# A change to a kernel

A Trainium2 kernel in raw Bass. Each change is traced through the code before it is run; then its result is given, and at the end why.

## The inputs

From the reference program:

~~~python
D_MODEL = 1024
BATCH = 1
SEQ = 256
DEPTH = 2
GRID_W = 64
CTX_LEN = 256
HEAD_DIM = 64
EPS = 1e-6
NEG = -1e30
FOURIER_WIDTH = D_MODEL // 2
FOURIER_GROUPS = 4
FOURIER_GROUP_CH = FOURIER_WIDTH // FOURIER_GROUPS
WIN_Q_HEADS = (D_MODEL // 2) // HEAD_DIM
WIN_KV_HEADS = 2
WIN_RADIUS = 128
WIN_BLOCK = 128
EV_IN_WIDTH = FOURIER_WIDTH + (WIN_Q_HEADS + 2 * WIN_KV_HEADS) * HEAD_DIM
EV_OUT_WIDTH = FOURIER_WIDTH + WIN_Q_HEADS * HEAD_DIM
NA_HEADS = D_MODEL // HEAD_DIM
NA_KH = 8
NA_KW = 16
ROPE_THETA = 10000.0
ROPE_FREQS = HEAD_DIM // 4
D_FF = ((8 * D_MODEL // 3 + 255) // 256) * 256
N_EVEN = (DEPTH + 1) // 2
N_ODD = DEPTH // 2
DEPTH_2 = 1
N_META = 16
D_HY = 512
HY_GROUPS = 8
HY_SHORT = 3
HY_EMB = 33
HY_BANDS = (HY_EMB - 1) // 2
HY_FFN = 64
HY_TARGET = 1e-2
HY_DECAY_HI = 0.3
HY_DECAY_LO = 1.5
D_RG = 1024
RG_HEADS = 8
RG_HEAD_DIM = D_RG // RG_HEADS
RG_CONV = 4
RG_C = 8.0
PEER_HEADS = 8
N_KEYS = 128
N_EXPERTS = N_KEYS * N_KEYS
D_KEY = 256
def setup_inputs(seed=0):
    out = dict(first_inputs(seed))
    for name, value in second_inputs(seed + 1).items():
        if name != "x":
            out[name + "_2"] = value
    return out
def setup_inputs(seed=0):
    import zlib
    import numpy as np
    out = dict(_drawn_inputs(seed))
    spreads = {}
    factors = {'norm1_g': 5.924,
     'norm2_g': 3.662,
     'ev_q_norm': 8.0,
     'ev_k_norm': 8.0,
     'ev_sink': 8.0,
     'od_q_norm': 8.0,
     'od_k_norm': 8.0,
     'od_rel_bias': 8.0,
     'g_final_2': 24.985,
     'b_gate_2': 54.832,
     'hy_freq_2': 37.477,
     'rg_gate_b_2': 200.0,
     'g_ffn_2': 200.0,
     'meta_2': 8.0,
     'g_mix_2': 8.0,
     'hy_conv_b_2': 8.0,
     'hy_w1_2': 2.699,
     'hy_b1_2': 2.699,
     'hy_w2_2': 2.814,
     'hy_b2_2': 3.702,
     'hy_w3_2': 2.704,
     'hy_b3_2': 3.581,
     'rg_conv_b_2': 64.0,
     'rg_gate_w_2': 18.192,
     'rg_lambda_2': 60.672}
    for name, (base, spread) in spreads.items():
        noise = np.random.default_rng([zlib.crc32(name.encode()), seed]).standard_normal(out[name].shape)
        drawn = base * np.exp(spread * noise) if base else spread * noise
        out[name] = __import__('jax').numpy.asarray(drawn.astype(out[name].dtype))
    for name, factor in factors.items():
        out[name] = (out[name] * factor).astype(out[name].dtype)
    return out
~~~

## The kernel

This version passes the check below. Parts that the changes do not touch are left out, as marked.

~~~python
from contextlib import ExitStack
import numpy as np
import concourse.bass as bass
from concourse import mybir
F32 = mybir.dt.float32
F32R = mybir.dt.float32r
U32 = mybir.dt.uint32
ALU = mybir.AluOpType
ACT = mybir.ActivationFunctionType
AX = mybir.AxisListType.X
P = 128
D = 1024
DC = D // P
L = 256
C = 256
T = L + C
# ... lines 17 to 23 left out
LT = META + L
# ... lines 25 to 31 left out
KEYS = 128
PH = 8
TOPK = 16
RING = 6
PARTS = 3
# ... lines 37 to 42 stand in the diff
          ("hy_out", 4), ("w_out2", 8), ("wq", 16), ("peer", 2 * KEYS)]
SLOT = {}
_at = 0
for _n, _c in STREAM:
    SLOT[_n] = _at
    _at += _c
NSLOTS = _at
SPLIT = ("ev_in", "ffn_gu0", "ffn_d0", "od_in", "ffn_gu1", "ffn_d1", "peer")
ORD = {}
# ... lines 52 to 59 left out
TILES = [("ev_in", 10), ("ev_out", 8), ("ffn_gu0", 2 * FC), ("ffn_d0", 8), ("od_in", 24), ("od_out", 8),
# ... lines 61 to 70 left out
PAR = {}
_at = 0
for _n, _c in PARAMS:
    PAR[_n] = _at
# ... lines 75 to 81 left out
R0 = 26624
SQ10, R10 = 24576, 25600
# ... lines 84 to 117 left out
Y0 = 0
GF0 = 2048
FS0 = 3072
Q0, S0, S20, TS0, TI0, TIF0 = 0, 6144, 10240, 14336, 14848, 15360
CD0, CD20, CS0, CI0 = 15872, 19968, 24064, 24320
# ... lines 123 to 129 stand in the diff
    SM[_n] = _at
    _at += _c
NSM = _at
PAR0 = SMALL0 + NSM
# ... lines 134 to 145 stand in the diff
        ring = ctx.enter_context(nc.sbuf_tensor("weight_ring", [P, RING * 1024], F32))
        with nc.sbuf_tensor("main_zone", [P, TAIL0], F32) as main_zone:
            with nc.sbuf_tensor("tail_zone", [P, SMALL0 - TAIL0], F32) as tail_zone:
                pass
        with nc.sbuf_tensor("residual_place", [P, H0], F32):
            with nc.sbuf_tensor("act_parts", [P, 2 * DC * T], F32R) as act_parts:
                with nc.sbuf_tensor("ffn_hidden_parts", [P, 2 * FC * T], F32R) as ffn_hidden_parts:
                    with nc.sbuf_tensor("first_w_parts", [P, PARTS * 2 * 1024], F32R) as first_w_parts:
                        pass
        ctx.enter_context(nc.sbuf_tensor("gates_place", [P, TAIL0], F32))
        n2_parts = ctx.enter_context(nc.sbuf_tensor("n2_parts", [P, 2 * DC * L], F32R))
        w_parts = ctx.enter_context(nc.sbuf_tensor("w_parts", [P, PARTS * 2 * 1024], F32R))
# ... lines 158 to 160 left out
        fwp = first_w_parts[:, :].rearrange("p (r h n) -> p r h n", r=PARTS, h=2)
        n2p = n2_parts[:, :].rearrange("p (h c n) -> p h c n", h=2, c=DC)
        wp = w_parts[:, :].rearrange("p (r h n) -> p r h n", r=PARTS, h=2)
        ap_ = a_parts[:, :].rearrange("p (r h n) -> p r h n", r=3, h=2)
        bank = [ctx.enter_context(nc.psum_tensor(f"bank{i}", [P, 512], F32)) for i in range(8)]
        def sem(name):
            return ctx.enter_context(nc.semaphore(name))
        def view(at, *dims, parts=P):
            n = int(np.prod(dims))
            if at >= SMALL0:
                v = small_zone[0:parts, at - SMALL0:at - SMALL0 + n]
            elif at >= TAIL0:
                assert at + n <= SMALL0
                v = tail_zone[0:parts, at - TAIL0:at - TAIL0 + n]
            else:
                assert at + n <= TAIL0
                v = main_zone[0:parts, at:at + n]
            if len(dims) == 2:
                return v.rearrange("p (a b) -> p a b", a=dims[0])
            if len(dims) == 3:
                return v.rearrange("p (a b c) -> p a b c", a=dims[0], b=dims[1])
            if len(dims) == 4:
                return v.rearrange("p (a b c d) -> p a b c d", a=dims[0], b=dims[1], c=dims[2])
            return v
        def small(name):
            return view(SMALL0 + SM[name], dict(SMALLS)[name])
        def par(name, i, parts=P):
            return view(PAR0 + PAR[name] + i, 1, parts=parts)
        ident, ones, block64, perm, iota = (small(n) for n in ("ident", "ones", "block", "perm", "iota"))
        landed = [sem(f"weights_landed{r}") for r in range(RING)]
        blocks_used = sem("weight_blocks_used")
        params_in = sem("params_in")
        x_in = sem("x_in")
        even_in = sem("even_tables_in")
        bias_in = sem("bias_in")
        hyena_in = sem("hyena_tables_in")
# ... lines 197 to 202 stand in the diff
        squares_ready = sem("squares_ready")
        sumsq_ready = sem("sumsq_ready")
        var_ready = sem("var_ready")
        std_ready = sem("std_ready")
        scaled_ready = sem("scaled_ready")
# ... lines 208 to 216 left out
        ada_rows = sem("ada_rows_ready")
        ada_rows_copied = sem("ada_rows_copied")
# ... lines 219 to 239 left out
        o_copied = sem("attention_out_copied")
# ... lines 241 to 301 left out
        H = view(H0, DC, T)
        HR = view(HR0, DC, LT)
        N2 = view(N20, DC, L)
        raw = view(P0, DC, T)
        gate_act = view(COS0, 2, T)
        TERMS = ((0, 0), (0, 1), (1, 0))
# ... lines 308 to 314 stand in the diff
            dict(src=X, n=T, out=H, sq=view(SQ0, DC, T), layer=0, which=1),
            dict(src=X, n=T, out=H, sq=view(H0, DC, T), layer=1, which=0),
            dict(src=X[:, :, 0:L], n=L, out=H[:, :, 0:L], sq=view(SQ0, DC, L), layer=1, which=1),
            dict(src=HR, n=LT, out=view(N0, DC, LT), sq=view(SQB0, DC, LT), gain="gmix"),
            dict(src=HR[:, :, META:LT], n=L, out=N2, sq=view(SQB0, DC, L), gain="gffn"),
        ]
        BEFORE = {1: "ev_out", 2: "ffn_d0", 3: "od_out", 5: "w_out2"}
# ... lines 322 to 326 left out
        V = [view(R0, 4, 1, P), view(V10, 4, 8, P)]
# ... lines 328 to 334 left out
        stat = view(ST0, 4, 2 * UNITS)
        QKN = [5, 16]
        CHUNKS = [[(4 + j, T, j // 4, SQ0 + j * T, R0 + j * T) for j in range(5)],
                  [(j, [L, T][j // 8], 2 + j // 8, SQ10 + j % 2 * T, R10 + j % 2 * T) for j in range(16)]]
        def units(l):
            for pair in range(ATT[l]["pairs"]):
                for qt in range(ATT[l]["qt"]):
                    for half in range(2):
                        yield pair, qt, half
# ... lines 344 to 347 left out
        block = ctx.enter_context(nc.Block())
        @block.sync
        def _(sp):
            def load(s):
                sp.dma_start(ring[:, (s % RING) * 1024:(s % RING + 1) * 1024], t["stream"][s, :, :]).then_inc(landed[s % RING], 16)
            for s in range(RING):
                load(s)
            def release(s):
                split, n, name, i = KIND[s - RING]
# ... lines 357 to 363 stand in the diff
            s = RING
            while s < NSLOTS:
                sem_, v = release(s)
                run = 1
                while s + run < NSLOTS and release(s + run) == (sem_, v + run):
# ... lines 369 to 385 left out
        @block.tensor
        def _(pe):
            def weights(s, i=None):
                v = 16 * (s // RING + 1)
                pe.wait_ge(landed[s % RING], v if i is None else i * 16 + v)
                return ring[:, (s % RING) * 1024:(s % RING + 1) * 1024].rearrange("p (k m) -> p k m", k=8)
            def bank_of(n, i=None):
                if n >= LB:
                    pe.wait_ge(tile_free, n - LB + 1 if i is None else i * RING + (n - LB + 1))
                return bank[n % LB]
            def project(name, count, rhs, w, start=0, until=None, normed_by=None):
                s0, n0 = SLOT[name], TILE[name]
                def tile(j, i=None):
                    wb = weights(s0 + j, i)
                    o = bank_of(n0 + j, i)
                    for k in range(DC):
                        if j == 0 and normed_by is not None:
                            pe.wait_ge(normed, DC * normed_by + k + 1)
                        mm = pe.matmul(o[:, 0:w], wb[:, k, :], rhs[:, k, :], start=(k == 0), stop=(k == DC - 1))
                        if k == 0:
                            mm.then_inc(blocks_used, 1)
# ... lines 407 to 421 left out
            def packed(name, tiles, chunks, rhs, w):
                for m in range(tiles):
                    o = bank_of(TILE[name] + m)
                    for k in range(chunks):
                        b = m * chunks + k
                        if b % 8 == 0:
                            wb = weights(SLOT[name] + b // 8)
                        mm = pe.matmul(o[:, 0:w], wb[:, b % 8, :], rhs(m, k), start=(k == 0), stop=(k == chunks - 1))
# ... lines 430 to 446 stand in the diff
                mm = pe.matmul(bank[6][:, 0:d["n"]], ones, d["sq"][:, c, :], start=(c == 0), stop=(c == DC - 1))
                if c == DC - 1:
                    mm.then_inc(sumsq_ready, 1)
# ... lines 450 to 458 stand in the diff
            def fourier():
                pr = projections[0]
                chan = view(DFTE0, 2 * P)
                toks = view(DFTE0 + 256, 2, 2, L)
                pe.wait_ge(even_in, 16 * 4)
                evacuated(pe, "ev_in", 10)
# ... lines 465 to 499 left out
            def rotate(j):
# ... lines 501 to 503 left out
                pe.matmul(bank[2 + j % 2][:, 0:T], perm, projections[0][:, CHUNKS[0][j][0], :],
                          start=True, stop=True).then_inc(rot_ready, 1)
            def v_turn(l, j):
                c0, done = [(9, 0), (16, 1)][l]
                evacuated(pe, ["ev_in", "od_in"][l], c0 + j + 1)
                if done + j >= 2:
                    pe.wait_ge(vt_copied, done + j - 1)
                for kt in range(4):
                    mm = pe.transpose(bank[6 + (done + j) % 2][:, kt * P:(kt + 1) * P],
                                      projections[l][:, c0 + j, kt * P:(kt + 1) * P], ident)
                mm.then_inc(vt_ready, 1)
            def attention(l):
# ... lines 516 to 520 left out
                def scores(i):
                    pair, qt, half = us[i]
                    h = slice(64 * half, 64 * half + 64)
# ... lines 524 to 530 left out
                def turn(i):
# ... lines 532 to 534 left out
                    for kt in range(4):
                        mm = pe.transpose(bank[2 + i % 2][:, kt * P:(kt + 1) * P],
                                          att_e[:, i % 2, kt * P:(kt + 1) * P], ident)
                    mm.then_inc(pt_ready, 1)
                def values(i):
                    pair, qt, half = us[i]
# ... lines 541 to 547 left out
                for i in range(UNITS + 3):
                    if i < UNITS:
                        scores(i)
                        n = len(fill[l])
                        for f in fill[l][i * n // UNITS:(i + 1) * n // UNITS]:
                            ada(*f)
# ... lines 554 to 558 left out
            def split_block(n, i=None):
                pe.wait_ge(w_lo, n + 1 if i is None else i * RING + (n + 1))
                return fwp[:, n % PARTS].rearrange("p h (k m) -> p h k m", k=DC)
            def split_tile(name, j, w, k_norm, i=None):
                wb = split_block(ORD[name] + j, i)
                o = bank_of(TILE[name] + j, i)
                for k in range(DC):
                    if j == 0:
                        pe.wait_ge(normed, DC * k_norm + k + 1)
                    for n, (hw, hx) in enumerate(TERMS):
                        mm = pe.matmul(o[:, 0:w], wb[:, hw, k, :], fin[:, hx, k, 0:w],
# ... lines 570 to 581 left out
            def down(l, w):
                evacuated(pe, f"ffn_gu{l}", 2 * FC)
                name = f"ffn_d{l}"
                for m in range(DC):
                    o = bank_of(TILE[name] + m)
                    for k in range(FC):
                        b = m * FC + k
                        if b % 8 == 0:
                            wb = split_block(ORD[name] + b // 8)
                        for n, (hw, hx) in enumerate(TERMS):
                            mm = pe.matmul(o[:, 0:w], wb[:, hw, b % 8, :], fhid[:, hx, k, 0:w],
                                           start=(k == 0 and n == 0), stop=(k == FC - 1 and n == 2))
                            if b % 8 == 0 and n == 0:
                                mm.then_inc(parts_begun, 1)
                    mm.then_inc(tile_ready, 1)
                    if l == 0 and m >= 1:
                        square_sum(2, m - 1)
                if l == 0:
# ... lines 600 to 620 stand in the diff
                    qk_sum(0, j - 5)
# ... lines 622 to 628 stand in the diff
                split_tile("od_in", j, T, 2)
                if 1 <= j <= 16:
                    qk_sum(1, j - 1)
# ... lines 632 to 638 stand in the diff
            pe.wait_ge(normed, DC * 5)
            n0 = view(N0, DC, LT)
            z = view(FILT0, LT, parts=EMB)
            w1 = view(FILT0 + LT, HF, parts=EMB)
            w2 = view(FILT0 + LT + HF, HF, parts=HF)
            w3 = view(FILT0 + LT + 2 * HF, 2 * HY, parts=HF + 1)
# ... lines 645 to 647 left out
            def rg_gates(d):
                pe.wait_ge(xc_ready, d + 1)
                name = f"rg_gate{d}"
                for m in range(16):
                    o = bank_of(TILE[name] + m)
                    if m % 8 == 0:
                        wb = weights(SLOT[name] + m // 8)
                    xc = view(XC0, RC, LT)[:, m % 8, :]
                    for h in range(2):
                        a, b = h * LT // 2, (h + 1) * LT // 2
                        mm = pe.matmul(o[:, a:b], wb[:, m % 8, :], xc[:, a:b], start=True, stop=True)
                        if h == 0 and m % 8 == 0:
                            mm.then_inc(blocks_used, 1)
# ... lines 661 to 698 left out
            for tt in range(3):
                if tt >= 1:
                    pe.wait_ge(ut_copied, tt)
                for c in range(HC):
                    mm = pe.transpose(bank[6 + tt % 2][0:TTW[tt], c * P:(c + 1) * P],
                                      vx[:, c, tt * P:tt * P + TTW[tt]], ident)
# ... lines 705 to 721 left out
            project_and_sum("w_out2", view(MG0, DC, L), L, 5)
# ... lines 723 to 741 left out
            for n, at in enumerate((E1F0, E2F0, GV0)):
                for tt in range(QT):
                    mm = pe.transpose(bank[4 + n][:, tt * P:(tt + 1) * P], view(at, QT, P)[:, tt, :], ident)
# ... lines 745 to 747 left out
            for n in range(4):
                for j in range(4):
                    c, tt = (n % 2) * 4 + j, n // 2
                    mm = pe.matmul(acc[n][:, j * P:(j + 1) * P], HR[:, c, META + tt * P:META + (tt + 1) * P], ident,
# ... lines 752 to 754 left out
            def gate_tokens(i=None):
                def at(v, per):
                    return v if i is None else i * per + v
                for g in range(4):
                    pe.wait_ge(oh1, at(4 * g + 4, 16))
                    pe.wait_ge(oh2, at(g // 2 + 1, 2))
                    if g % 2:
                        pe.wait_ge(oh2_pool, at(g // 2 + 1, 2))
                    if i is not None:
                        pe.wait_ge(gate_copied, at(g - 3, 4))
# ... lines 765 to 774 left out
            def up(e, b, i=None):
                pe.wait_ge(w_lo, B + b + 1 if i is None else i * RING + (B + b + 1))
                w = wp[:, (B + b) % PARTS].rearrange("p h (k m) -> p h k m", k=DC)
# ... lines 778 to 784 left out
            def spread(e, b, i=None, last=False):
                pe.wait_ge(ea_ready, e + 1 if i is None else i * 3 + (e + 1))
                pe.wait_ge(w_lo, B + b + 1 if i is None else i * RING + (B + b + 1))
                for n in range(4):
                    for m, (ha, hw) in enumerate(TERMS):
                        mm = pe.matmul(acc[n][:, :], ap_[:, e % 3, ha, (n // 2) * P:(n // 2 + 1) * P],
                                       wp[:, (B + b) % PARTS, hw, (n % 2) * 512:(n % 2 + 1) * 512], start=False,
# ... lines 792 to 807 left out
        @block.scalar
        def _(act):
            links = [0]
            def link(ins):
                links[0] += 1
                ins.then_inc(act_chain, 1)
                act.wait_ge(act_chain, links[0])
# ... lines 815 to 820 stand in the diff
                    if k == 0:
                        act.wait_ge(x_in, 32)
                    else:
                        act.wait_ge(x_ready, 1)
# ... lines 825 to 836 stand in the diff
                    return
                for c in range(DC):
                    act.wait_ge(scaled_ready, DC * k + c + 1)
                    for a, b, s in halves(d["n"]):
                        shift = MOD[:, d["layer"], 24 * d["which"] + c, s:s + 1]
# ... lines 842 to 846 left out
            def project_in(l, name, j, first):
                if j == 0:
                    high(name, PARTS - 1)
                b = tile(name, j)
                if first <= j < first + QKN[l]:
                    c, w, g, sq_at, r_at = CHUNKS[l][j - first]
# ... lines 853 to 855 left out
                act.activation(projections[l][:, j, :], b[:, :], ACT.Copy).then_inc(tile_free, 1)
                if j + PARTS < dict(TILES)[name]:
                    high(name, j + PARTS)
# ... lines 859 to 863 left out
            def v_copy(l, j):
# ... lines 865 to 868 left out
                act.activation(V[l][:, :, j, :], bank[6 + (done + j) % 2][:, :].rearrange("p (k n) -> p k n", k=4),
                               ACT.Copy).then_inc(vt_copied, 1)
            def attention(l):
                u0 = l * UNITS
                for i in range(UNITS + 2):
# ... lines 874 to 881 left out
                    if 0 <= j < UNITS:
# ... lines 883 to 885 left out
                        act.activation(att_pt[:, j % 2], bank[2 + j % 2][:, :].rearrange("p (k n) -> p k n", k=4),
                                       ACT.Copy).then_inc(pt_copied, 1)
            def high(name, b, i=None, parts=None):
                s, n = SLOT[name] + b, ORD[name] + b
                v = 16 * (s // RING + 1)
                act.wait_ge(landed[s % RING], v if i is None else i * 16 + v)
                if n >= PARTS:
                    act.wait_ge(parts_begun, n - PARTS + 2 if i is None else i * RING + (n - PARTS + 2))
                parts = fwp if parts is None else parts
                act.activation(parts[:, n % PARTS, 0, :], ring[:, (s % RING) * 1024:(s % RING + 1) * 1024],
                               ACT.Copy).then_inc(w_hi, 1)
            def ffn(l, w):
                name = f"ffn_gu{l}"
                high(name, PARTS - 1)
                for m in range(FC):
# ... lines 901 to 903 left out
                    act.activation(gate_act[:, m % 2, 0:w], b[:, 0:w], ACT.Silu).then_inc(silu_ready, 1)
                    for b in (2 * m + 3, 2 * m + 4):
                        if b < 2 * FC:
                            high(name, b)
                done = 0
                for m in range(DC):
                    until = down_blocks(m)
                    for b in range(done, until):
                        high(f"ffn_d{l}", b)
                    done = until
                    if l == 0:
                        if m == DC - 1:
                            for b in range(PARTS - 1):
                                high("od_in", b)
                        square(2, m)
            def before_ffn(l):
                for c in range(DC):
                    if c == DC - 1:
                        for b in range(PARTS - 1):
# ... lines 923 to 929 stand in the diff
                if j >= 6:
                    qk_root(0, j - 6)
            qk_root(0, 4)
            for u in range(9):
                if u < 8:
                    act.wait_ge(f1_ready, u + 1)
                    if u >= 2:
                        act.wait_ge(f2_ready, u - 1)
                    act.activation(view(SQ0 + 4096 + 512 * (u % 2), 512), bank[4 + u % 2][:, :], ACT.Copy).then_inc(f1_copied, 1)
                if u >= 1:
                    v = u - 1
                    act.wait_ge(f2_ready, v + 1)
# ... lines 942 to 947 stand in the diff
            norm(2)
            for j in range(24):
                project_in(1, "od_in", j, 0)
                if 2 <= j < 18:
                    qk_root(1, j - 2)
# ... lines 953 to 958 stand in the diff
            norm(4)
            XC, RG, IG, TG = (view(a, RC, LT) for a in (XC0, RG0, IG0, TG0))
            hid = view(HID0, 4, LT)
            ut, uf, kf = view(UT0, 3, HY), view(UF0, 2, 3, HY), view(KF0, 2, 3, HY)
            def split2(a, b):
                for j in range(a, b):
                    name, first = [("w_in2a", 0), ("w_in2b", 16), ("w_in2c", 28)][(j >= 16) + (j >= 28)]
                    p = tile(name, j - first)[:, 0:LT]
                    if j < 8:
                        last = act.activation(PR[:, 12 + j, :], p, ACT.Copy)
                    elif j < 16:
                        last = act.activation(PR[:, 12 + j, :], p, ACT.Gelu_apprx_tanh)
                    elif j < 28:
                        last = act.activation(PR[:, j - 16, :], p, ACT.Copy)
# ... lines 973 to 992 left out
            def dft_copy(n):
# ... lines 994 to 996 left out
                act.activation([uf, kf][kind // 2][:, kind % 2, f, :], bank[4 + k % 2][:, :], ACT.Copy).then_inc(dft_copied, 1)
# ... lines 998 to 1020 left out
            for m in range(DC):
                p = tile("rg_out", m)
                act.activation(MG[:, m, :], p[:, 0:L], ACT.Copy).then_inc(tile_free, 1)
            for tt in range(3):
                act.wait_ge(ut_ready, tt + 1)
                act.activation(ut[0:TTW[tt], tt, :], bank[6 + tt % 2][0:TTW[tt], :], ACT.Copy).then_inc(ut_copied, 1)
# ... lines 1027 to 1034 left out
            def key_scores(g):
                for tt in range(QT):
                    n = QT * g + tt
                    act.wait_ge(ks_ready, n + 1)
                    act.activation(s[:, tt, g, :], bank[4 + n % 2][:, :], ACT.Copy).then_inc(ks_copied, 1)
            for j in range(16):
                b = tile("wq", j)
                last = act.activation(q[:, j, :], b[:, 0:L], ACT.Copy)
# ... lines 1043 to 1049 left out
            for n, at in enumerate((E1T0, E2T0, GT0)):
                act.wait_ge(picks_t, n + 1)
                act.activation(view(at, L), bank[4 + n][:, 0:L], ACT.Copy).then_inc(picks_copied, 1)
            gates = view(0, KEYS, L)
            act.wait_ge(n2_split, 1)
            with act.Fori(0, L // 16) as i:
                for g in range(4):
                    act.wait_ge(gate_psum, i * 4 + (g + 1))
                    act.activation(gates[:, :, bass.ds(i * 16 + 4 * g, 4)].rearrange("p e t -> p t e"),
                                   bank[g][:, :].rearrange("p (t e) -> p t e", t=4), ACT.Copy).then_inc(gate_copied, 1)
            act.wait_ge(gate_copied, L // 4)
            s0 = SLOT["peer"]
            def gelu(e, i=None):
                act.wait_ge(eu_ready, e + 1 if i is None else i * 3 + (e + 1))
                b = bank[e % 3][:, 0:L]
                act.activation(b, b, ACT.Gelu_apprx_tanh).then_inc(gelu_ready, 1)
            high("peer", 0, None, wp)
            for e in range(3):
                high("peer", 2 * e + 1, None, wp)
                gelu(e)
                high("peer", 2 * e + 2, None, wp)
            with act.Fori(1, KEYS // 3) as i:
                for e in range(3):
                    high("peer", 2 * e + 1, i, wp)
                    gelu(e, i)
                    high("peer", 2 * e + 2, i, wp)
            e = KEYS // 3 * 3
            high("peer", 2 * e + 1, None, wp)
            gelu(e)
            high("peer", 2 * e + 2, None, wp)
            gelu(e + 1)
            high("peer", 2 * KEYS - 1, None, wp)
# ... lines 1082 to 1087 left out
        @block.vector
        def _(dve):
# ... lines 1090 to 1094 left out
            def ts(o, a, s1, s2, op0, op1=None):
                if op1 is None:
                    return dve.tensor_scalar(o, a, s1, None, op0)
                return dve.tensor_scalar(o, a, s1, s2, op0, op1)
            def stt(o, a, s, b, op0, op1):
                return dve.scalar_tensor_tensor(out=o, in0=a, scalar=s, in1=b, op0=op0, op1=op1)
            def tt_(o, a, b, op):
# ... lines 1102 to 1109 stand in the diff
                g = view(PAR0 + PAR[["n1g", "n2g"][which]] + 8 * l, DC, 1).broadcast_to([P, DC, 2])
                link(tt_(GA[:, l, which], GA[:, l, which], g, ALU.mult))
            def norm(k):
                d = norms[k]
                n = d["n"]
# ... lines 1115 to 1118 left out
                shift = lambda c, s: MOD[:, d["layer"], 24 * d["which"] + c, s:s + 1]
# ... lines 1120 to 1125 left out
                for c in range(DC):
# ... lines 1127 to 1130 left out
                    for a, b, s in halves(n):
                        last = stt(raw[:, c, a:b], d["src"][:, c, a:b], GA[:, d["layer"], d["which"], c, s:s + 1],
# ... lines 1133 to 1141 left out
            def qk_norm(l):
                base = sum(QKN[:l])
                name = ["ev_in", "od_in"][l]
                count = dict(TILES)[name]
                first, lag = [(4, 1), (0, 1)][l]
                split = PARTS - 1
                for j, (c, w, g, sq_at, r_at) in enumerate(CHUNKS[l]):
                    while split < min(count, first + j + lag + PARTS + 1):
# ... lines 1150 to 1171 left out
                tt_(projections[0][:, 4:9, :], view(R0, 5, T), view(SQ0, 5, T), ALU.add).then_inc(qk_ready, 1)
            def attention(l):
# ... lines 1174 to 1180 left out
                for i in range(UNITS + 3):
                    if i < UNITS:
                        pair, qt, half = us[i]
# ... lines 1184 to 1188 left out
                        if l == 0:
                            dve.tensor_copy(s[:, T:T + 1], par("sink", pair + 4 * half))
                            last = stt(s[:, 0:T], b[:, 0:T], HD ** -0.5, mask_e[:, qt, :], ALU.mult, ALU.add)
                        else:
# ... lines 1193 to 1195 left out
                            last = stt(s[:, 0:L], b[:, 0:L], HD ** -0.5, bias[qt][pair // 4][:, 2 * (pair % 4) + half, :], ALU.mult, ALU.add)
# ... lines 1197 to 1206 left out
                    if 0 <= j < UNITS:
                        pair, qt, half = us[j]
                        h = slice(64 * half, 64 * half + 64)
                        dve.wait_ge(o_ready, u0 + j + 1)
                        dve.tensor_copy(H[h, MIXC[l] + pair, qt * P:(qt + 1) * P], bank[4 + j % 2][h, 0:P]).then_inc(o_copied, 1)
            def residual(name, l, chunk, w):
                for m in range(DC):
                    if m == DC - 1:
                        for n in range(PARTS - 1):
# ... lines 1216 to 1220 left out
            def low(name, b, i=None, parts=None):
                s, n = SLOT[name] + b, ORD[name] + b
                dve.wait_ge(w_hi, n + 1 if i is None else i * RING + (n + 1))
                parts = fwp if parts is None else parts
                tt_(parts[:, n % PARTS, 1, :], ring[:, (s % RING) * 1024:(s % RING + 1) * 1024],
                    parts[:, n % PARTS, 0, :].bitcast(F32), ALU.subtract).then_inc(w_lo, 1)
            def ffn(l, w):
                name = f"ffn_gu{l}"
                low(name, PARTS - 1)
# ... lines 1230 to 1240 left out
                for m in range(DC):
# ... lines 1242 to 1244 left out
                    done = until
                    if l == 0 and m == DC - 1:
                        for n in range(PARTS - 1):
                            low("od_in", n)
                    b = tile(name, m)
# ... lines 1250 to 1255 stand in the diff
            mods(0, 0)
            norm(0)
            qk_norm(0)
            attention(0)
            mods(0, 1)
            mods(1, 0)
            residual("ev_out", 0, 16, T)
# ... lines 1263 to 1268 left out
            residual("od_out", 1, 16, L)
# ... lines 1270 to 1275 left out
            lam = view(PAR0 + PAR["rlam"], 16)
# ... lines 1277 to 1315 left out
            def rg_scan(d):
                dve.wait_ge(mult_ready, d + 1)
                first = slice(0, 1) if d == 0 else slice(LT - 1, LT)
                link(dve.memset(TG[:, :, first], 1.0))
# ... lines 1320 to 1443 left out
            for g in range(PH // 2):
# ... lines 1445 to 1467 left out
                for half, (rank, dst) in enumerate(((CHF0, E1F0), (CLF0, E2F0))):
                    span = slice(2 * g * TOPK, 2 * (g + 1) * TOPK)
                    for tt in range(QT):
                        last = tt_(EQ[:, tt], view(rank, QT, P)[:, tt, span].unsqueeze(2).broadcast_to([P, 2 * TOPK, TOPK]),
                                   small("iota16").unsqueeze(1).broadcast_to([P, 2 * TOPK, TOPK]), ALU.is_equal)
                    link(last)
                    for tt in range(QT):
                        for j in range(2):
                            e = EQ[:, tt, j * TOPK:(j + 1) * TOPK, :]
                            key = TIh[:, tt * PH + 2 * g + j, half, :]
# ... lines 1478 to 1489 left out
            def rows(i=None):
                def col(v, j, n=1):
                    return v[:, j:j + n] if i is None else v[:, bass.ds(i * 16 + j, n)]
                for g in range(2):
                    if i is not None:
                        dve.wait_ge(gate_psum, i * 4 + (2 * g - 2))
                    tt_(one2[:, 8 * g:8 * g + OWN2, :], col(e2, 8 * g, OWN2).unsqueeze(2).broadcast_to([P, OWN2, P]),
                        iota.unsqueeze(1).broadcast_to([P, OWN2, P]), ALU.is_equal).then_inc(oh2, 1)
                    for j in range(8 * g, 8 * g + 8):
                        ts(one1[:, j, :], iota, col(e1, j), col(gt, j), ALU.is_equal, ALU.mult).then_inc(oh1, 1)
# ... lines 1500 to 1504 left out
            s0 = SLOT["peer"]
            def activate(e, i=None):
                p = bank[e % 3][:, 0:L]
                dve.wait_ge(gelu_ready, e + 1 if i is None else i * 3 + (e + 1))
                g = gates[:, e, :] if i is None else gates[:, bass.ds(i * 3 + e, 1), :].rearrange("p a t -> p (a t)")
                tt_(p, p, g, ALU.mult).then_inc(a_full, 1)
                dve.wait_ge(a_full, e + 1 if i is None else i * 3 + (e + 1))
                if i is not None:
# ... lines 1513 to 1516 left out
                dve.wait_ge(a_hi, e + 1 if i is None else i * 3 + (e + 1))
# ... lines 1518 to 1545 left out
        @block.gpsimd
        def _(pool):
            pool.dma_start(view(SMALL0, NSM), t["smalls"][:, :]).then_inc(params_in, 16)
            pool.dma_start(view(PAR0, NPAR), t["params"][:, :]).then_inc(params_in, 16)
# ... lines 1550 to 1557 left out
            pool.tensor_tensor(view(R0, 5, T), projections[0][:, 4:9, :],
# ... lines 1559 to 1588 left out
            pool.dma_start(view(FILT0, LT, parts=EMB), t["hyena_z"][:, :]).then_inc(hyena_in, 16)
            pool.dma_start(view(FILT0 + LT, HF, parts=EMB), t["hy_w1"][:, :]).then_inc(hyena_in, 16)
            pool.dma_start(view(FILT0 + LT + HF, HF, parts=HF), t["hy_w2"][:, :]).then_inc(hyena_in, 16)
            pool.dma_start(view(FILT0 + LT + 2 * HF, 2 * HY, parts=HF + 1), t["hy_w3"][:, :]).then_inc(hyena_in, 16)
# ... lines 1593 to 1597 left out
            staged = view(ST0, 2, 8 - OWN2)
# ... lines 1599 to 1601 left out
            def second_rows(g):
                for j in range(8 - OWN2):
                    last = pool.tensor_scalar(one2[:, 8 * g + OWN2 + j], iota, staged[:, g, j:j + 1], None, ALU.is_equal)
# ... lines 1605 to 1621 left out
def tables():
    f = np.float32
    smalls = np.zeros((P, NSM), f)
    smalls[:, SM["ident"]:SM["ident"] + P] = np.eye(P)
    smalls[:, SM["ones"]:SM["ones"] + P] = 1
    smalls[:, SM["block"]:SM["block"] + P] = np.kron(np.eye(2), np.ones((64, 64)))
    perm = np.zeros((P, P), f)
    for m in range(P):
        if m % 32 < 16:
            perm[m + 16, m] = -1
        else:
            perm[m - 16, m] = 1
# ... lines 1634 to 1639 stand in the diff
    cos, sin = np.ones((P, T), f), np.zeros((P, T), f)
    for m in range(P):
        a = ang[:, (m % 64) // 32 * 16 + m % 16].astype(np.float64)
        cos[m, :L], sin[m, :L] = np.cos(a), np.sin(a)
    c = 2 * np.pi * (np.outer(np.arange(P), np.arange(P)) % P) / P
    n = 2 * np.pi * (np.outer(np.arange(L), np.arange(L)) % L) / L
    scale = 1 / np.sqrt(P * L)
    chan = np.concatenate([np.cos(c) * scale, np.sin(c) * scale], 1)
    toks = np.stack([np.cos(n), -np.sin(n)]).reshape(2, 2, P, L).transpose(2, 0, 1, 3).reshape(P, -1)
    dft_even = np.concatenate([chan, toks], 1).astype(f)
    me = np.zeros((T, T), f)
    q, k = np.arange(L)[:, None], np.arange(L)[None]
    me[:L, :L] = np.where(np.abs(k - q) <= 128, 0, NEG)
    me[L:, :L] = NEG
    mask_even = me.reshape(4, P, T).transpose(1, 0, 2).reshape(P, -1)
    cq = np.arange(64)
# ... lines 1656 to 1659 left out
    a = 2 * np.pi * (np.outer(np.arange(LT), np.arange(nf)) % N) / N
    def rows(m, n):
        o = np.zeros((3 * P, n))
        o[:m.shape[0], :m.shape[1]] = m
        return o.reshape(3, P, n).transpose(1, 0, 2).reshape(P, -1).astype(f)
# ... lines 1665 to 1671 left out
    w = (f(2 * np.pi / LT) * np.arange(LT, dtype=f))[:, None]
# ... lines 1673 to 1675 left out
    return dict(smalls=smalls, rope_cos=cos, rope_sin=sin, dft_even=dft_even, mask_even=mask_even,
# ... lines 1677 to 1679 left out
def tiled(w):
    k, m = w.shape[0] // P, w.shape[1] // P
    return packed8(w.reshape(k, P, m, P).transpose(2, 0, 1, 3).reshape(m * k, P, P))
def packed8(parts):
    return np.ascontiguousarray(parts.reshape(-1, 8, P, P).transpose(0, 2, 1, 3)).reshape(-1, P, 8 * P)
def woven(a, b):
    return np.stack([a, b], 1).reshape(-1, P, 8 * P)
def layout(x):
    pair = np.concatenate([np.arange(64) + 64 * h for j in range(4) for h in (j, j + 4)])
    ev_in, ev_out = x["ev_w_in"][0], x["ev_w_out"][0]
    ev_in = np.concatenate([ev_in[:, :512], ev_in[:, 512 + pair], ev_in[:, 1024:]], 1)
    ev_out = np.concatenate([ev_out[:512], ev_out[512 + pair]], 0)
    u = np.ascontiguousarray(x["peer_u_2"][0].reshape(KEYS, KEYS, DC, P).transpose(1, 3, 2, 0)).reshape(KEYS, P, D)
    v = x["peer_v_2"][0].reshape(KEYS, KEYS, D).transpose(1, 0, 2)
    parts = {
        "ev_in": tiled(ev_in), "ev_out": tiled(ev_out),
        "od_in": tiled(x["od_w_in"][0]), "od_out": tiled(x["od_w_out"][0]),
        "hy_out": tiled(x["hy_out_2"][0]),
        "rg_out": tiled(x["rg_out_2"][0]), "w_out2": tiled(x["w_out_2"][0]), "wq": tiled(x["peer_wq_2"][0]),
        "peer": np.concatenate([u[0:1], woven(u[1:], v[:-1]), v[-1:]], 0),
    }
    w2 = x["w_in_2"][0]
    w2 = tiled(np.concatenate([w2[:, 1536:3584], w2[:, :1536], w2[:, 3584:]], 1))
    parts["w_in2a"], parts["w_in2b"], parts["w_in2c"] = w2[:16], w2[16:28], w2[28:]
# ... lines 1704 to 1710 stand in the diff
    stream = np.empty((NSLOTS, P, 1024), np.float32)
    for name, count in STREAM:
        assert parts[name].shape[0] == count, (name, parts[name].shape)
        stream[SLOT[name]:SLOT[name] + count] = parts.pop(name)
    def cols(a):
        a = np.asarray(a)
        return a.reshape(-1, P).T
# ... lines 1718 to 1721 left out
    vals = {
        "c": np.stack([x["c"][0].reshape(DC, P).T, x["c_ctx"].reshape(DC, P).T], 2).reshape(P, 16),
# ... lines 1724 to 1735 left out
    cq = np.arange(64)
    dc = np.clip(cq[None] - cq[:, None] + 15, 0, 30)
    rb = x["od_rel_bias"][0][:, 4:11][:, :, dc].transpose(0, 2, 1, 3).reshape(16, 64, 7 * 64)
    return dict(
# ... lines 1740 to 1742 left out
        keysT=x["peer_keys_2"][0].transpose(3, 0, 1, 2).reshape(P, -1), g_final=x["g_final_2"],
# ... lines 1744 to 1759 left out
~~~

## The check

Each version is built for the chip and then run in the instruction-level simulator with its race detector on. The run must end, and the outputs must be finite and agree with the reference within bounds. A version can fail by a data race, a semaphore race, a deadlock, NaN or inf, wrong values, a read of memory that it has not written, or a refusal by the build. The simulator fills memory that was never written with NaN and refuses most reads of bytes that still belong to an earlier tile. The race detector takes semaphore waits and drains, with what follows from them, as order. Queue order serves between TensorE's matmuls and transposes, except in the row-tile case below; on another engine it does not order a compute instruction's write after an earlier compute instruction's read, whatever the distance. It also counts as data races, when nothing orders them, two engines on one PSUM bank and 32-partition quadrant, reads included; two matmuls from different row tiles of one tiling mode into one bank and quadrant; and two Pool instructions in which different Q7 cores both read or both write the same 16 partitions, the cores being counted from each operand's start partition. A wait on an engine's compute instruction covers its earlier compute instructions. Most reads of SBUF or PSUM bytes last written under another tensor's name are refused, padding included.

## Change 1, to the kernel above

~~~diff
--- before.py
+++ after.py
@@ -37,6 +37,7 @@
 LB = 3
 LOWEST = -3.0e38
 OWN2 = 4
+CONDW = 42
 STREAM = [("ada0a", 16), ("ev_in", 10), ("ada0b", 32), ("ada1a", 16), ("ev_out", 8), ("ffn_gu0", 2 * FC), ("ffn_d0", FC),
           ("od_in", 24), ("ada1b", 32), ("od_out", 8), ("ffn_gu1", 2 * FC), ("ffn_d1", FC),
           ("w_in2a", 16), ("rg_gate0", 2), ("w_in2b", 12), ("rg_gate1", 2), ("w_in2c", 16), ("rg_out", 8),
@@ -123,7 +124,8 @@
 CH0, CL0, CHF0, CLF0, EQ0, EQ20 = 24576, 24832, 25088, 25344, 25600, 27648
 E1F0, E2F0, GV0, GM0 = 29696, 29952, 30208, 30464
 TAIL0 = 32768
-SMALLS = [("ident", 128), ("ones", 128), ("block", 128), ("perm", 128), ("iota", 128), ("iota16", 16)]
+SMALLS = [("ident", 128), ("ones", 128), ("block", 128), ("perm", 128), ("iota", 128), ("iota16", 16),
+          ("pick", 12)]
 SM = {}
 _at = 0
 for _n, _c in SMALLS:
@@ -134,12 +136,14 @@
 MOD0 = PAR0 + NPAR
 GA0 = MOD0 + 192
 CS_0 = GA0 + 64
-ST0 = CS_0 + 16
+ST0 = CS_0 + DC * CONDW
 RS0 = ST0 + 256
 SP0 = RS0 + 512
 NSMALL = SP0 + 96 - SMALL0
 ATT = [dict(pairs=4, qt=4), dict(pairs=8, qt=2)]
 UNITS = 32
+def ada_strip(k, half):
+    return (2 * k + k // 4 % 2) % 4 ^ half
 def build(nc, t, out):
     with ExitStack() as ctx:
         small_zone = ctx.enter_context(nc.sbuf_tensor("small_zone", [P, NSMALL], F32))
@@ -197,6 +201,7 @@
         meta_in = sem("meta_tokens_in")
         keys_in = sem("keys_in")
         gfinal_in = sem("gfinal_in")
+        cond_cleared = sem("cond_cleared")
         cond_ready = sem("cond_ready")
         ada_ready = sem("ada_ready")
         mods_ready = sem("mods_ready")
@@ -308,7 +313,10 @@
         rstd = view(RS0, T)
         MOD = view(MOD0, 2, 48, 2)
         GA = view(GA0, 2, 2, DC, 2)
-        silu_c = view(CS_0, DC, 2)
+        cond = view(CS_0, DC, CONDW)
+        ada_cols = [bank[7][:, 0:32], bank[7][:, 0:96], bank[7][:, 0:64]]
+        ada_sums = [view(R0, 2, 512), view(R0, 2, 512), view(SQ10, 2, 512)]
+        ADA_BANKS = [(0, 1), (6, 7), (6, 7)]
         PR = view(PR0, 44, LT)
         norms = [
             dict(src=X, n=T, out=H, sq=view(SQ0, DC, T), layer=0, which=0),
@@ -357,7 +365,7 @@
                 if split:
                     return w_lo, n + 1
                 if name == "ada0a" and KIND[s - RING + 1][0]:
-                    return ada_rows, 4
+                    return ada_rows, 1
                 if KIND[s - RING + 1][0]:
                     return tile_free, TILE[name] + dict(TILES)[name]
                 return blocks_used, n + 2
@@ -430,17 +438,29 @@
                         if b % 8 == 0:
                             mm.then_inc(blocks_used, 1)
                     mm.then_inc(tile_ready, 1)
-            def ada(name, j, col, signal=False):
-                wb = weights(SLOT[name] + j)
-                o = bank[6 if name == "ada1a" else 7][:, col:col + 2]
-                for k in range(DC):
-                    mm = pe.matmul(o, wb[:, k, :], silu_c[:, k, :], start=(k == 0), stop=(k == DC - 1))
-                    if k == 0:
+            def ada(phase, name, b, row, first, last):
+                wb = weights(SLOT[name] + b).rearrange("p k m -> p (k m)")
+                k = b % DC
+                for half in range(2):
+                    strip = 32 * ada_strip(k, half)
+                    mm = pe.matmul(bank[ADA_BANKS[phase][half]][strip:strip + 32, :],
+                                   cond[:, k, 10 - 2 * row:42 - 2 * row], wb[:, half * 512:(half + 1) * 512],
+                                   start=(first and k in (0, 1, 4, 5)), stop=(last and k in (2, 3, 6, 7)))
+                    if half == 0:
                         mm.then_inc(blocks_used, 1)
-                if signal:
-                    mm.then_inc(ada_ready, 1)
-            fill = [[("ada0b", j, 32 + 2 * j, j == 31) for j in range(32)] + [("ada1a", j, 2 * j, j == 15) for j in range(16)],
-                    [("ada1b", j, 32 + 2 * j, j == 31) for j in range(32)]]
+                if last and k == DC - 1:
+                    mm.then_inc(ada_rows, 1)
+            def ada_turn(phase):
+                nj = [2, 6, 4][phase]
+                pe.wait_ge(ada_rows_copied, 2 * (phase + 1))
+                o = ada_cols[phase].rearrange("p (j m s) -> p j m s", m=DC, s=2)
+                for m in range(DC):
+                    mm = pe.matmul(o[:, :, m, :], ada_sums[phase][:, m // 4, m % 4 * P:(m % 4 + 1) * P],
+                                   small("pick")[:, 0:2 * nj], start=True, stop=True)
+                mm.then_inc(ada_ready, 1)
+            fill = [[(1, name, b, row0 + b // DC, row0 + b // DC == 0, row0 + b // DC == 5)
+                     for name, n, row0 in (("ada0b", 32, 0), ("ada1a", 16, 4)) for b in range(n)],
+                    [(2, "ada1b", b, b // DC, b // DC == 0, b // DC == 3) for b in range(32)]]
             def square_sum(k, c):
                 d = norms[k]
                 pe.wait_ge(squares_ready, squared(k, c))
@@ -450,9 +470,11 @@
             def norm(k):
                 for c in range(DC):
                     square_sum(k, c)
-            def project_and_sum(name, rhs, w, k):
+            def project_and_sum(name, rhs, w, k, phase=None):
                 for m in range(DC):
                     project(name, DC, rhs, w, m, m + 1)
+                    if m == 0 and phase is not None:
+                        ada_turn(phase)
                     if m >= 1:
                         square_sum(k, m - 1)
                 square_sum(k, DC - 1)
@@ -600,21 +622,11 @@
                     square_sum(2, DC - 1)
             pe.wait_ge(params_in, 32)
             pe.wait_ge(cond_ready, 1)
-            for j in range(16):
-                wb = weights(SLOT["ada0a"] + j)
-                for k in range(DC):
-                    mm = pe.matmul(bank[j // 4][0:2, (j % 4) * P:(j % 4 + 1) * P], silu_c[:, k, :], wb[:, k, :],
-                                   start=(k == 0), stop=(k == DC - 1))
-                    if k == 0:
-                        mm.then_inc(blocks_used, 1)
-                if j % 4 == 3:
-                    mm.then_inc(ada_rows, 1)
-                if j == 7:
+            for b in range(16):
+                ada(0, "ada0a", b, b // DC, b // DC == 0, b // DC == 1)
+                if b == 7:
                     norm(0)
-            for j in range(16):
-                pe.wait_ge(ada_rows_copied, j // 4 + 1)
-                mm = pe.transpose(bank[7][:, 2 * j:2 * j + 2], view(R0 + j * P, P, parts=2), ident[0:2, 0:2])
-            mm.then_inc(ada_ready, 1)
+            ada_turn(0)
             for j in range(10):
                 split_tile("ev_in", j, T, 0)
                 if j >= 5:
@@ -622,7 +634,7 @@
             fourier()
             v_turn(0, 0)
             attention(0)
-            project_and_sum("ev_out", H, T, 1)
+            project_and_sum("ev_out", H, T, 1, 1)
             gate_up(0, T)
             down(0, T)
             for j in range(24):
@@ -632,7 +644,7 @@
             for j in range(8):
                 v_turn(1, j)
             attention(1)
-            project_and_sum("od_out", H[:, :, 0:L], L, 3)
+            project_and_sum("od_out", H[:, :, 0:L], L, 3, 2)
             gate_up(1, L)
             down(1, L)
             norm(4)
@@ -815,6 +827,11 @@
             def square(k, c):
                 evacuated(act, BEFORE[k], c + 1)
                 act.activation(norms[k]["sq"][:, c, :], norms[k]["src"][:, c, :], ACT.Square).then_inc(squares_ready, 1)
+            def ada_copy(phase):
+                act.wait_ge(ada_rows, phase + 1)
+                for half in range(2):
+                    act.activation(ada_sums[phase][:, half, :], bank[ADA_BANKS[phase][half]][:, :],
+                                   ACT.Copy).then_inc(ada_rows_copied, 1)
             def norm(k):
                 d = norms[k]
                 if k not in BEFORE:
@@ -825,12 +842,9 @@
                         act.wait_ge(meta_in, 16)
                     act.activation(d["sq"], d["src"], ACT.Square).then_inc(squares_ready, 1)
                     if k == 0:
-                        for g in range(4):
-                            if g == 3:
-                                for b in range(PARTS - 1):
-                                    high("ev_in", b)
-                            act.wait_ge(ada_rows, g + 1)
-                            act.activation(view(R0 + g * T, T, parts=2), bank[g][0:2, :], ACT.Copy).then_inc(ada_rows_copied, 1)
+                        for b in range(PARTS - 1):
+                            high("ev_in", b)
+                        ada_copy(0)
                 act.wait_ge(var_ready, k + 1)
                 act.activation(rstd[:, 0:d["n"]], rstd[:, 0:d["n"]], ACT.Sqrt).then_inc(std_ready, 1)
                 if k >= 4:
@@ -923,7 +937,8 @@
                             high(f"ffn_gu{l}", b)
                     square(2 * l + 1, c)
             act.wait_ge(params_in, 32)
-            act.activation(silu_c, view(PAR0 + PAR["c"], DC, 2), ACT.Silu).then_inc(cond_ready, 1)
+            act.wait_ge(cond_cleared, 1)
+            act.activation(cond[:, :, 10:12], view(PAR0 + PAR["c"], DC, 2), ACT.Silu).then_inc(cond_ready, 1)
             norm(0)
             for j in range(10):
                 project_in(0, "ev_in", j, 4)
@@ -942,6 +957,7 @@
                     act.activation(H[:, v // 2, (v % 2) * L:(v % 2 + 1) * L], bank[6 + v % 2][:, 0:L], ACT.Copy).then_inc(f2_copied, 1)
             v_copy(0, 0)
             attention(0)
+            ada_copy(1)
             before_ffn(0)
             norm(1)
             ffn(0, T)
@@ -953,6 +969,7 @@
             for j in range(8):
                 v_copy(1, j)
             attention(1)
+            ada_copy(2)
             before_ffn(1)
             norm(3)
             ffn(1, L)
@@ -1102,8 +1119,9 @@
                 return dve.tensor_tensor(o, a, b, op)
             def mods(l, which):
                 a, b = [(0, 16), (16, 48)][which]
-                dve.wait_ge(ada_ready, 2 * l + which + 1)
-                p = bank[6 if (l, which) == (1, 0) else 7][:, 2 * a:2 * b].rearrange("p (a b) -> p a b", b=2)
+                phase, at = {(0, 0): (0, 0), (0, 1): (1, 0), (1, 0): (1, 64), (1, 1): (2, 0)}[l, which]
+                dve.wait_ge(ada_ready, phase + 1)
+                p = ada_cols[phase][:, at:at + 2 * (b - a)].rearrange("p (a b) -> p a b", b=2)
                 bias_ = view(PAR0 + PAR["ada_b"] + 48 * l + a, b - a, 1).broadcast_to([P, b - a, 2])
                 link(tt_(MOD[:, l, a:b], p, bias_, ALU.add))
                 link(ts(GA[:, l, which], MOD[:, l, 24 * which + 8:24 * which + 16, :], 1.0, None, ALU.add))
@@ -1250,6 +1268,7 @@
                     for a, e, s in halves(w):
                         last = stt(X[:, m, a:e], b[:, a:e], MOD[:, l, 40 + m, s:s + 1], X[:, m, a:e], ALU.mult, ALU.add)
                     last.then_inc(tile_free, 1)
+            dve.memset(cond, 0.0).then_inc(cond_cleared, 1)
             dve.wait_ge(params_in, 32)
             for b in range(PARTS - 1):
                 low("ev_in", b)
@@ -1634,6 +1653,7 @@
     smalls[:, SM["perm"]:SM["perm"] + P] = perm
     smalls[:, SM["iota"]:SM["iota"] + P] = np.arange(P)
     smalls[:, SM["iota16"]:SM["iota16"] + 16] = np.arange(16)
+    smalls[:, SM["pick"]:SM["pick"] + 12] = (np.arange(P) % 32)[:, None] == np.arange(12)
     tok = np.arange(L)
     inv = np.power(f(10000.0), -np.arange(16, dtype=f) / f(16)).astype(f)
     ang = np.concatenate([(tok // 64).astype(f)[:, None] * inv, (tok % 64).astype(f)[:, None] * inv], 1)
@@ -1704,7 +1724,7 @@
     gates = packed8(x["rg_gate_w_2"][0].reshape(32, P, P))
     parts["rg_gate0"], parts["rg_gate1"] = gates[:2], gates[2:]
     for l in range(2):
-        ada = tiled(x["ada_w"][l])
+        ada = x["ada_w"][l].reshape(DC, P, 6, 1024).transpose(2, 0, 1, 3).reshape(48, P, 1024)
         parts[f"ada{l}a"], parts[f"ada{l}b"] = ada[:16], ada[16:]
         parts[f"ffn_gu{l}"] = woven(tiled(x["ffn_w_gate"][l]), tiled(x["ffn_w_up"][l]))
         parts[f"ffn_d{l}"] = tiled(x["ffn_w_down"][l])
~~~

### Trace

1. The diff, hunk by hunk.
 - `CONDW = 42`, a 12-column small `pick`, `CS_0` area 16 to 336 floats.
 - `ada_strip` picks one of four 32-partition strips.
 - New semaphore `cond_cleared`; `silu_c` becomes `cond`; `ada_cols` (bank 7), `ada_sums` (SBUF at `R0`, `R0`, `SQ10`), `ADA_BANKS` (0,1), (6,7), (6,7).
 - `release`: `ada_rows` 4 to 1.
 - PE: `ada` makes two 512-wide matmuls per block; `ada_turn` waits, then eight matmuls with `pick`; `fill` retupled.
 - `project_and_sum` gains `phase`; phase 0 loop rewritten; calls pass 1 and 2.
 - ACT: `ada_copy`, called in `norm(0)` and after each `attention`; silu goes to `cond[:, :, 10:12]`.
 - DVE: `mods` reads `ada_cols`; a memset of `cond`.
 - Tables: `pick`, and `ada_w` relaid as row, k, partition, 1024.

2. Strips and accumulation. For half 0, k = 0..7 give 0,2,0,2,1,3,1,3; half 1 gives 1,3,1,3,0,2,0,2. Does each bank quadrant get exactly one start? Starts come at k = 0,1,4,5 of row 0: strips 0,2,1,3 in one bank and 1,3,0,2 in the other. The Trainium skill's PSUM page says a first matmul clears bits over the bank times the quadrants it writes, so no start disturbs another strip. Later rows add. All use 128 rows of the array, so no two row tiles meet in one bank.

3. The stationary slice `cond[:, k, 10 - 2 * row:42 - 2 * row]`. Row 0 is 10..41, row 5 is 0..31, inside 42. The two nonzero columns land on output rows 2·row and 2·row+1; the rest add zero. `pick` keeps p % 32 == c, summing the four strips. Column j·16 + 2m + s is chunk 8j+m, which fits `mods`: starts 0, 0, 64, 0, widths 32, 64, 32, 64. The relaid `ada_w` gives block row·8 + k, matching `b // DC` and `b % DC`. Values agree.

4. Who writes `cond`? `dve.memset(cond, 0.0).then_inc(cond_cleared, 1)`, then ACT waits `cond_cleared` 1, writes columns 10:12 and raises `cond_ready`, on which PE waits. `pick` arrives with the smalls; PE waits `params_in` 32. Both are covered.

5. Ring release. `blocks_used` rises on half 0 of each block, and half 1 reads the slot afterwards. Release waits for n+2, that is block n+1's first matmul, which completes after block n's second. The last `ada0a` block uses `ada_rows` 1, placed on its half 1 at k = 7. The count closes.

6. Phase 0 for deadlock. PE runs blocks 0..7, `norm(0)`, blocks 8..15, then waits `ada_rows_copied` 2. ACT squares, does `high("ev_in", 0)` and `1`, which need slots 16 and 17 (`blocks_used` 12 and 13; PE passes 12 and 13 at blocks 11 and 12, with no wait on ACT beyond the squares), then waits `ada_rows` 1 and copies. DVE needs `ada_ready` 1 before the variance. No cycle. Banks 0 and 1 are read by ACT before tiles 0 and 1 of `ev_in` overwrite them, because `ada_turn(0)` waits for the copies.

7. Phase 1, banks 6 and 7 during attention(0). The first fill, at i = 0, writes bank 6, which `v_turn(0, 0)` has just filled for `v_copy`. Is the copy waited for first? The head of PE's `attention` (516-520) and part of `scores` are left out. The earlier version wrote bank 7 at i = 0 of attention(1), after `v_turn(1, 6)` in bank 7, where `v_turn(1, 7)` waits only for `vt_copied` 7; a wait on `vt_copied` in those lines is therefore suggested. No verdict rests on this.

8. Squares into bank 6 after phase 1: `square_sum(1, 0)` waits for a square that ACT issues in `before_ffn(0)`, after `ada_copy(1)` has read bank 6. Bank 7 is written by `ada_turn(1)` only after `ada_rows_copied` 4. DVE takes `mods(0, 1)` and `mods(1, 0)` before `residual`; PE's first `ev_out` tile needs neither. No cycle appears.

9. The SBUF targets. `ada_sums[1]` is `view(R0, 2, 512)`: floats 26624..27647. What lives there in attention(0)? `V = [view(R0, 4, 1, P), ...]`: V[0] is 26624..27135, exactly half 0 of `ada_sums[1]`. `v_copy(0, 0)` fills it, and it is the attended value matrix for `values(i)`, units 0..31. In phase 0 V[0] was not yet written, so only phase 1 collides.

10. Does something hold ACT's copy until the last `values`? PE's loop runs `range(UNITS + 3)`, i = 0..34. The last fill is at i = 31 ((32·48)//32 = 48), raising `ada_rows` to 2. The transposes, ACT's `pt_copied` and `values` for the last units come at later turns: the three extra trips are this lag. ACT's loop runs `range(UNITS + 2)` and ends with the copy of `att_pt` for unit 31, giving the last `pt_copied`. `values(31)` needs that copy's result, so it runs after ACT's loop body is finished.

11. The next ACT instruction is `ada_copy(1)`: `act.wait_ge(ada_rows, phase + 1)`, value 2, already met at PE's trip 31. It then writes `ada_sums[phase][:, 0, :]`, floats 26624..27135, while PE's `values(31)` reads V[0] there. `values(31)` waits on ACT's earlier copy, not on this one, and ACT has no wait on `o_ready` between them. An earlier wait inside ACT's hidden loop lines cannot cover `values(31)`, since that matmul needs the loop's own last instruction. The Trainium skill's overview says engines are independent and ordered only by semaphores, so the read and the write are unordered on every schedule.

12. Phase 2 writes `SQ10`, 24576..25599. V[1] is at `V10`, whose value is left out, so this cannot be tested.

13. Space: the growth is 332 floats, 1328 bytes per partition; NPAR is not printed, so the total cannot be formed.

14. Weighing. The certain fault is the overwrite of V[0] by `ada_copy(1)` beside the final `values` matmuls. It should be reported as an unordered SBUF read and write between PE and ACT. The build's view of the strided `ada_turn` output and the hidden space sum are lesser risks. The forecast is a data race.

Verdict before the run: it fails with a data race (chance of passing: 6 in 100).

### Result

The version failed with a data race.

~~~text
RaceCondition: Single-core race (core 0)
WRITE(main_zone) without proper synchronization with prior op READ(main_zone) which is PE instruction #727, but this WRITE is only synchronized with PE instructions through #726.
Prior Instruction I-1625 :  PE Matmult wait:S[attention_out_copied]>=29 out=[dt.float32@bank4_set:[[512, 128], [1, 128]]] in=[dt.float32@tail_zone_set+4128:[[9728, 128], [1, 128]], dt.float32@main_zone_set+26624:[[32768, 128], [1, 128]]] start_tensor_calc=True stop_tensor_calc=False tile_size=(128, 128) tile_position=(0, 0) 
Current Instruction I-6584 : ACT Activation wait:S[ada_rows_ready]>=2 out=[dt.float32@main_zone_set+26624:[[32768, 128], [1, 512]]] in=[dt.float32@bank6_set:[[512, 128], [1, 512]], 0, 1, 0] func=ActivationFunctionType.Copy  update:S[ada_rows_copied]++1
~~~

## Trying a fix

Step 11 of the trace already found this fault. The message's READ, PE #727 at main_zone+26624, is unit 30's first V[0] matmul, waiting for `attention_out_copied` 29; I-6584, the `ada_copy(1)` WRITE, follows only #726. ACT must wait for every `values` completion.

~~~diff
--- before.py
+++ after.py
@@ -830,4 +830,6 @@
             def ada_copy(phase):
                 act.wait_ge(ada_rows, phase + 1)
+                if phase:
+                    act.wait_ge(o_ready, UNITS * phase)
                 for half in range(2):
                     act.activation(ada_sums[phase][:, half, :], bank[ADA_BANKS[phase][half]][:, :],
~~~

DVE's waits show one `o_ready` increment per unit, so 32 and 64 cover all values matmuls of attention 0 and 1. PE reaches both counts before `ada_turn` waits on ACT, so no cycle appears. The same wait guards `SQ10` if V[1] lies there. Remaining risks are the left-out head of the second attention, where the fills now start in bank 6, and later users of the target bytes. A pass is more likely than not. Chance of passing: 82 in 100.

The patched version passed the check.

The run confirms the added waits on `o_ready`; the version was not run on a chip. The patch cures the fault and keeps `R0` and `SQ10`, giving up any overlap of the copies with the last `values`. Counting one `o_ready` per unit, and naming unit 30, infer the left-out `values` lines from printed waits. `V10` is left out, so phase 2's wait may be more order than needed. Moving the targets in `ada_sums` could also serve.

## Why change 1 failed

The rule, from the Trainium skill's overview, is that engines run independently and are ordered only by semaphores. It calls unsynchronised access to the same memory a real hazard, so on a chip attention may read the `ada` sums in place of values (not run). Before the change, ACT copied ada rows to `R0` only in `norm(0)`, before `V[0]` was filled; the later ada results stayed in PSUM until `mods`.

The trace in hindsight. The forecast was right. Step 9 decided it by overlaying `ada_sums[1]` on `V[0]`; steps 10 and 11 showed that nothing holds ACT back. Step 11 argued with `values(31)`, which is equally unordered; the reported reader is likely `values(30)`, one unit earlier.

Step 10's account of the last `pt_copied` and the lag rested on left-out loop lines, and the message agrees with it.

The patched version keeps the banks, the strips, the strided `ada_turn` output and the space growth, so the doubts of steps 7 and 13 and the lesser risks of step 14 are settled for this check. Step 12 stays open: phase 2 now waits for the last `values` as well, so the pass does not tell whether `V[1]` overlaps `SQ10`.

To carry over. When a change parks a new result in a reused SBUF region, compare its range with every live view that shares bytes with it, whatever its base. Then check that the write is ordered, directly or through other waits, after the last reads of those bytes on other engines, here the trailing attention trips after the final fill.
